# A change to a kernel

A Trainium2 kernel in Tile. Each change is traced through the code before it is run; then its result is given, and at the end why.

## The inputs

From the reference program:

~~~python
D_MODEL = 1024
BATCH = 1
SEQ = 1024
DEPTH = 1
D_MIX = D_MODEL
D_CONV = D_MIX // 2
CONV_GROUPS = 8
CONV_GROUP_DIM = D_CONV // CONV_GROUPS
CONV_WIDTH = 3
GDN_HEADS = 4
GDN_HEAD_DIM = (D_MIX - D_CONV) // GDN_HEADS
GDN_WIDTH = GDN_HEADS * GDN_HEAD_DIM
GDN_CONV_WIDTH = 4
GDN_CHUNK = 64
D_FF = 2816
NORM_EPS = 1e-6
D_IN_PROJ = 3 * D_CONV + 4 * GDN_WIDTH + 2 * GDN_HEADS
kernel_name = 'hybrid_conv_gdn_macaron'
_drawn_inputs = setup_inputs
def setup_inputs(seed: int = 0) -> dict:
    key = jax.random.key(seed)
    ks = jax.random.split(key, 20)
    nrm = lambda k_, shape, fan_in: jax.random.normal(k_, shape, jnp.float32) * (fan_in ** -0.5)
    gain = lambda k_, shape: 1.0 + 0.05 * jax.random.normal(k_, shape, jnp.float32)
    L = DEPTH
    return {
        'x': jax.random.normal(ks[0], (BATCH, SEQ, D_MODEL), jnp.float32),
        'ffn1_norm': gain(ks[1], (L, D_MODEL)),
        'ffn1_w_in': nrm(ks[2], (L, D_MODEL, 2 * D_FF), D_MODEL),
        'ffn1_w_out': nrm(ks[3], (L, D_FF, D_MODEL), D_FF),
        'mix_norm': gain(ks[4], (L, D_MODEL)),
        'w_mix_in': nrm(ks[5], (L, D_MODEL, D_IN_PROJ), D_MODEL),
        'conv_short_w': nrm(ks[6], (L, CONV_WIDTH, D_CONV), CONV_WIDTH),
        'conv_out_norm': gain(ks[7], (L, D_CONV)),
        'gdn_conv_w': nrm(ks[8], (L, GDN_CONV_WIDTH, 3 * GDN_WIDTH), GDN_CONV_WIDTH),
        'gdn_A_log': jnp.log(jax.random.uniform(ks[9], (L, GDN_HEADS), jnp.float32, 1.0, 16.0)),
        'gdn_dt_bias': 1.0 + 0.1 * jax.random.normal(ks[10], (L, GDN_HEADS), jnp.float32),
        'gdn_out_norm': gain(ks[11], (L, GDN_HEAD_DIM)),
        'w_mix_out': nrm(ks[12], (L, D_MIX, D_MODEL), D_MIX),
        'ffn2_norm': gain(ks[13], (L, D_MODEL)),
        'ffn2_w_in': nrm(ks[14], (L, D_MODEL, 2 * D_FF), D_MODEL),
        'ffn2_w_out': nrm(ks[15], (L, D_FF, D_MODEL), D_FF),
        'final_norm': gain(ks[16], (D_MODEL,)),
    }
def setup_inputs(seed=0):
    import zlib
    import numpy as np
    out = dict(_drawn_inputs(seed))
    spreads = {}
    factors = {'gdn_A_log': 3.363, 'gdn_dt_bias': 8.0, 'gdn_out_norm': 3.82, 'ffn2_norm': 3.404}
    for name, (base, spread) in spreads.items():
        noise = np.random.default_rng([zlib.crc32(name.encode()), seed]).standard_normal(out[name].shape)
        drawn = base * np.exp(spread * noise) if base else spread * noise
        out[name] = __import__('jax').numpy.asarray(drawn.astype(out[name].dtype))
    for name, factor in factors.items():
        out[name] = (out[name] * factor).astype(out[name].dtype)
    return out
~~~

## The kernel

This version passes the check below. Parts that the changes do not touch are left out, as marked.

~~~python
from contextlib import ExitStack
import concourse.bass as bass
import concourse.tile as tile
from concourse import mybir
from concourse._compat import with_exitstack
F32 = mybir.dt.float32
F32R = mybir.dt.float32r
AF = mybir.ActivationFunctionType
ALU = mybir.AluOpType
P = 128
D = 1024
T = 1024
KT = D // P
KH = KT // 2
HALF = 512
NH = T // HALF
# ... lines 17 to 19 left out
HEADS = 4
C = 128
NCH = T // C
CPH = NCH // NH
EPS = 1e-6
SLOTS = 56
RAWS = 8
WBUFS = 7
TEMPS = 16
AHEAD_PREP, AHEAD_LOAD = 4, 9
# ... lines 30 to 35 stand in the diff
C_M1 = C_IDB + BLK
C_MB = C_M1 + BLK
C_IND = C_MB + BLK * len(LEVELS)
C_PN = C_IND + 2
C_PP = C_PN + 8
NCONST = C_PP + 8
# ... lines 42 to 50 left out
def tile_hybrid(
    ctx: ExitStack,
    tc: tile.TileContext,
    xT: bass.AP,
    w1_in: bass.AP,
# ... lines 56 to 58 left out
    w_z: bass.AP,
    w_cv: bass.AP,
    w_mo: bass.AP,
    w2_in: bass.AP,
# ... lines 63 to 66 left out
):
    nc = tc.nc
    PS = bass.MemoryType.PSUM
    const = ctx.enter_context(tc.tile_pool(name="const", bufs=1))
    dram = ctx.enter_context(tc.tile_pool(name="dram", bufs=1, space=bass.MemoryType.DRAM))
    wp = ctx.enter_context(tc.tile_pool(name="wp", bufs=1))
    xp = ctx.enter_context(tc.tile_pool(name="xp", bufs=1))
    def slot(dt, name):
        return xp.tile([P, HALF], dt, name=name, tag="s", bufs=SLOTS)
    def raw_tile(name="raw"):
        return wp.tile([P, HALF], F32, name=name, tag="raw", bufs=RAWS)
    def tt_tile(name):
        return wp.tile([P, HALF], F32, name=name, tag="tt", bufs=4)
    def load(src):
        raw = raw_tile()
        tc.keep_in_program_order(nc.sync.dma_start(out=raw, in_=src))
        return raw
    def split(src, alloc, names=("hi", "lo")):
        hi = alloc(F32R, names[0])
        lo = alloc(F32R, names[1])
        tc.keep_in_program_order(nc.scalar.copy(out=hi, in_=src))
        nc.vector.tensor_tensor(out=lo, in0=src, in1=hi.bitcast(F32), op=ALU.subtract)
        return hi, lo
    def wsplit(src):
# ... lines 91 to 106 stand in the diff
        return scope["ps"].tile([P, 512], F32, name=f"ps_{tag}", tag=tag, bufs=bufs)
    def temp(dt, name):
        return temp4(dt, name)[:, 0:HALF]
    def temp4(dt, name):
        return scope["sb"].tile([P, HALF + 4], dt, name=name, tag="t", bufs=scope["temps"])
    vs = const.tile([P, NVEC], F32, name="vs")
    nc.sync.dma_start(out=vs, in_=vec)
    cs = const.tile([P, NCONST], F32, name="cs")
    early = const.tile([P, 1], F32, name="early")
    nc.vector.memset(early, 0.0)
    nc.scalar.activation(out=early, in_=early, func=AF.Square)
# ... lines 118 to 135 left out
    count, queue = [0], []
    def later(n, f):
        queue.append((count[0] + n, f))
    def tick():
        count[0] += 1
        due = [f for n, f in queue if n <= count[0]]
        queue[:] = [e for e in queue if e[0] > count[0]]
        for f in due:
            f()
# ... lines 145 to 153 left out
    class Norm:
        def __init__(self, hh, bank="ps"):
            self.hh, self.acc, self.rb, self.bank, self.waiting = hh, None, None, bank, []
        def square(self, d, eng=None):
            sq = temp(F32, "sq" if self.acc is not None else "nacc")
            nc.scalar.activation(out=sq, in_=self.hh[d], func=AF.Square)
            if self.acc is not None:
                (eng or nc.gpsimd).tensor_tensor(out=self.acc, in0=self.acc, in1=sq, op=ALU.add)
            else:
                self.acc = sq
        def reduce(self):
            cp = psum(self.bank)
            for b in range(4):
                tc.keep_in_program_order(
# ... lines 168 to 170 left out
            nc.vector.tensor_scalar(out=ms, in0=cp[:, 0:4], scalar1=1.0 / D, scalar2=EPS,
                                    op0=ALU.mult, op1=ALU.add)
            self.rs = const.tile([P, 4], F32, name="rs", tag="rs", bufs=4)
            nc.gpsimd.tensor_tensor(out=self.rs, in0=ms, in1=pneg[:, 0:4], op=ALU.pow)
        def spread(self):
            ps = psum(self.bank)
            for b in range(4):
                tc.keep_in_program_order(
                    nc.tensor.matmul(out=ps[:, b * P:(b + 1) * P], lhsT=self.rs[:, b:b + 1].broadcast_to([P, P]),
                                     rhs=ident, start=True, stop=True))
            self.rb = const.tile([P, HALF], F32, name="rb", tag="rb", bufs=2)
            nc.scalar.copy(out=self.rb, in_=ps)
            for f in self.waiting:
                f()
        def after(self, n, m):
            later(n, self.reduce)
            later(n + m, self.spread)
        def then(self, f):
            if self.rb is None:
                self.waiting.append(f)
            else:
                f()
# ... lines 193 to 199 stand in the diff
            hd_ = self.h[0][d]
            xh = slot(F32R, "xh")
            xl = slot(F32R, "xl")
            nc.scalar.activation(out=xh, in_=hd_, func=AF.Copy, scale=self.gain(d))
# ... lines 204 to 238 stand in the diff
                b["S4"][k] = split(s4, slot)
    class Pair:
        def __init__(self, x, norms, srcs, dest, done):
            self.x, self.norms, self.srcs, self.dest, self.done = x, norms, srcs, dest, done
            self.early, self.r, self.t, self.w = False, {}, {}, {}
        def get(self, *names):
            for n in names:
                row, col_ = int(n[1]) - 1, int(n[2]) - 1
                self.r[n] = load(self.srcs[col_][:, row * HALF:(row + 1) * HALF])
        def ready(self, n, src=None):
            self.w[n] = wsplit(self.r[n] if src is None else src)
        def tsum(self, n, p, q, op):
            self.t[n] = tt_tile(n)
            pool_tt(self.t[n], p, q, op)
            self.ready(n, self.t[n])
        def head1(self, first=None):
            self.early = True
            def run():
# ... lines 257 to 263 stand in the diff
                 lambda: self.ready("B21"), lambda: self.get("B21"))
        def body(self):
            r, t = self.r, self.t
            def blocks(n):
                return self.x.b[n]
            def run_p1():
                self.x_ps = psum()
                prod(self.x_ps, self.w.pop("B11"), blocks("A11"), True)
                self.p1 = temp(F32, "p1")
                nc.vector.tensor_tensor(out=self.p1, in0=self.x_ps, in1=self.norms[0].rb, op=ALU.mult)
            def prep_p6():
                t["T1"] = tt_tile("T1")
# ... lines 276 to 283 stand in the diff
                nc.vector.tensor_tensor(out=self.u2, in0=self.y, in1=self.p1, op=ALU.add)
            def run_p5():
                self.z = psum()
                prod(self.z, self.w.pop("T1"), blocks("S1"), True)
            def run_p7():
                prod(self.y, self.w.pop("T3"), blocks("S3"), False)
                u3 = temp(F32, "u3")
                nc.vector.tensor_tensor(out=u3, in0=self.y, in1=self.p1, op=ALU.add)
                nc.vector.tensor_tensor(out=self.dest("C22"), in0=self.z, in1=u3, op=ALU.add)
                self.done("C22")
            def run_p2():
                if not self.early:
                    prod(self.x_ps, self.w.pop("B21"), blocks("A12"), False)
                nc.vector.tensor_tensor(out=self.dest("C11"), in0=self.x_ps, in1=self.norms[0].rb, op=ALU.mult)
                self.done("C11")
            def run_p4():
                prod(self.y, self.w.pop("T4"), blocks("A22"), False)
                nc.vector.tensor_tensor(out=self.dest("C21"), in0=self.y, in1=self.p1, op=ALU.add)
                self.done("C21")
            def run_p3():
                prod(self.z, self.w.pop("B22"), blocks("S4"), False)
                nc.vector.tensor_tensor(out=self.dest("C12"), in0=self.z, in1=self.u2, op=ALU.add)
                self.done("C12")
            early = self.early
            if not early:
                task(run_p1, lambda: self.ready("B11"), lambda: self.get("B11"))
            task(run_p6, prep_p6, lambda: self.get(*["B11"] * early, "B12", "B22"))
            task(run_p5, lambda: self.ready("T1", t["T1"]))
            task(run_p7, lambda: self.tsum("T3", r["B22"], r["B12"], ALU.subtract))
            task(run_p2, None if early else lambda: self.ready("B21"), lambda: self.get("B21"))
            task(run_p4, lambda: self.tsum("T4", r["B21"], t["T2"], ALU.add))
            task(run_p3, lambda: self.ready("B22"))
    def gate_pair(x, norms, w_in, j, gs, store):
        t = {}
        def dest(n):
            t[n] = temp(F32, "g" + n)
            return t[n]
        def done(n):
            if n in ("C11", "C21"):
                nc.scalar.activation(out=t[n], in_=t[n], func=AF.Silu)
            other = {"C11": "C12", "C12": "C11", "C21": "C22", "C22": "C21"}[n]
            if other in t:
                hf = 0 if n in ("C11", "C12") else 1
                g = t["C12"] if hf == 0 else t["C22"]
                nc.vector.tensor_tensor(out=g, in0=g, in1=t["C21" if hf else "C11"], op=ALU.mult)
                gs[j, hf] = g
# ... lines 330 to 336 stand in the diff
            nc.sync.dma_start(out=g_dr[n][k], in_=g)
        def store(j, hf):
            k = j // 2
            if hf == 0:
                put("A11" if j % 2 == 0 else "A12", k, gs[j, 0])
            elif j % 2:
# ... lines 343 to 358 stand in the diff
        return g_dr
    def ffn_out(acc, g_dr, w_out, t1_done, t2_done):
        tsum = {}
        rows = {"B11": (0, 0), "B12": (0, 1), "B21": (1, 0), "B22": (1, 1)}
        def get(n, k):
            row, c = rows[n]
            return load(w_out[2 * k + row][:, c * HALF:(c + 1) * HALF])
        def step(banks, a, b, k, start):
            r, ops = {}, {}
            def loads():
                r["x"] = load(g_dr[a][k])
                for n in {"T1": (), "T3": (), "nT2": ("B11", "B12", "B22"), "T4": ("B21",)}.get(b, (b,)):
                    r[n] = get(n, k)
            def ready():
                if b == "nT2":
                    for n in ("T1", "nT2", "T3"):
                        tsum[n, k] = slot(F32, n)
                    pool_tt(tsum["T1", k], r["B12"], r["B11"], ALU.subtract)
                    pool_tt(tsum["nT2", k], tsum["T1", k], r["B22"], ALU.subtract)
                    pool_tt(tsum["T3", k], r["B22"], r["B12"], ALU.subtract)
                if b == "T4":
                    t = tsum[b, k] = tsum.pop(("nT2", k))
                    pool_tt(t, t, r["B21"], ALU.add)
                ops["x"] = split(r["x"], temp, ("ghi", "glo"))
                ops["w"] = wsplit(tsum[b, k] if b[0] != "B" else r[b])
            def run():
                x, w = ops["x"], ops["w"]
                if start and k == 0:
                    banks[:] = [psum() for _ in range(KH)]
                for d in range(KH):
# ... lines 389 to 391 left out
        def product(banks, a, b, start, *to, then=None, after=None):
            for k in range(NK):
                step(banks, a, b, k, start)
            def add():
# ... lines 396 to 402 left out
                if after is not None:
                    after()
            task(add)
# ... lines 406 to 408 left out
        product(ba, "nS2", "nT2", False, "C21")
        product(bb, "S4", "B22", True, "C12")
        product(ba, "S1", "T1", False, "C12", "C22", after=t1_done)
        product(bb, "S3", "T3", True, "C21", "C22", then=lambda d: t2_done(d + KH))
        product(ba, "A22", "T4", True, "C21", then=t2_done)
    def scoped(stack, name, temps=0):
        scope["sb"] = stack.enter_context(tc.tile_pool(name=name, bufs=1))
        scope["ps"] = stack.enter_context(tc.tile_pool(name=name + "ps", bufs=1, space=PS))
        scope["temps"] = temps
    def residual(src):
        tiles = [[None] * KT for _ in range(NH)]
        def fill():
            for hf in range(NH):
                for d in range(KT):
                    tiles[hf][d] = slot(F32, "h")
                    nc.sync.dma_start(out=tiles[hf][d], in_=src[hf][d])
        return tiles, fill
    h = [[slot(F32, "h") for d in range(KT)] for hf in range(NH)]
    h_dr = [[dram.tile([P, HALF], F32, name=f"h_dr{hf}{d}") for d in range(KT)] for hf in range(NH)]
    with ExitStack() as stack:
        scoped(stack, "f1", TEMPS)
        x = Blocks(h, "ffn1")
        norms = [Norm(h[hf]) for hf in range(NH)]
        firsts = []
        for d in range(KT):
            nc.sync.dma_start(out=h[0][d], in_=xT[0, d])
# ... lines 435 to 453 stand in the diff
        nm = [Norm(acc[hf]) for hf in range(NH)]
        def t1_done():
            for d in range(KT):
                xm.plain1(d)
# ... lines 458 to 466 stand in the diff
        nc.sync.dma_start(out=wba[:, 0:KT, :], in_=w_ba)
        nc.vector.tensor_tensor(out=wba[:, KT:12, :], in0=wba[:, KH:KT, :], in1=wba[:, 0:KH, :], op=ALU.subtract)
        wba2 = const.tile([P, 12, 16], F32R, name="wba2")
        nc.scalar.copy(out=wba2[:, :, 0:8], in_=wba)
        nc.vector.tensor_tensor(out=wba2[:, :, 8:16], in0=wba, in1=wba2[:, :, 0:8].bitcast(F32), op=ALU.subtract)
        ba = const.tile([P, NCH, 8], F32, name="ba")
        def project_ba(hf):
            pb = psum()
            parts = ([(0, "A11"), (KH, "A12")], [(0, "S1"), (KT, "A22")])[hf]
            steps = [(w0 + k, xm.b[n][k][i]) for w0, n in parts for k in range(KH) for i in range(2)]
            for n, (k, v) in enumerate(steps):
# ... lines 478 to 483 stand in the diff
                                    identity=ident[0:16, 0:16])
            ptv = pt[:, 0:16 * CPH].rearrange("p (c e) -> p c e", e=16)
            bl = const.tile([P, CPH, 8], F32, name="bl", tag="bl", bufs=1)
            nc.vector.tensor_copy(out=bl, in_=ptv[:, :, 8:16])
            bah = ba[:, hf * CPH:(hf + 1) * CPH, :]
            if hf == 0:
                nc.vector.tensor_tensor(out=bl, in0=ptv[:, :, 0:8], in1=bl, op=ALU.add)
# ... lines 491 to 496 stand in the diff
            return ap.rearrange("p (c e) -> p c e", e=HEADS)
        beta = small("beta")
        gcol = small("gcol")
        def gates():
            nc.scalar.activation(out=ch(beta), in_=ba[:, :, 0:4], func=AF.Exp, scale=-1.0)
            nc.vector.tensor_scalar(out=beta, in0=beta, scalar1=1.0, scalar2=None, op0=ALU.add)
            nc.vector.reciprocal(out=beta, in_=beta)
            ya = small("ya")
            nc.vector.tensor_tensor(out=ch(ya), in0=ba[:, :, 4:8],
                                    in1=vs[:, V_DT:V_DT + 4].unsqueeze(1).broadcast_to([P, NCH, HEADS]), op=ALU.add)
            ny = small("ny")
            nc.vector.tensor_scalar(out=ny, in0=ya, scalar1=-1.0, scalar2=None, op0=ALU.mult)
            nc.vector.tensor_tensor(out=ny, in0=ny, in1=ya, op=ALU.min)
            nc.scalar.activation(out=ny, in_=ny, func=AF.Exp)
            ealog = small("ealog", 4)
            nc.scalar.activation(out=ealog, in_=vs[:, V_AL:V_AL + 4], func=AF.Exp)
            ut = small("ut")
            nc.vector.tensor_scalar(out=ut, in0=ny, scalar1=2.0, scalar2=None, op0=ALU.add)
            nc.vector.reciprocal(out=ut, in_=ut)
            nc.vector.tensor_tensor(out=ut, in0=ut, in1=ny, op=ALU.mult)
            s2 = small("s2")
            nc.vector.tensor_tensor(out=s2, in0=ut, in1=ut, op=ALU.mult)
            poly = small("poly")
            nc.vector.tensor_scalar(out=poly, in0=s2, scalar1=1.0 / 15, scalar2=1.0 / 13, op0=ALU.mult, op1=ALU.add)
            for n in (11, 9, 7, 5, 3, 1):
                nc.vector.tensor_tensor(out=poly, in0=poly, in1=s2, op=ALU.mult)
                nc.vector.tensor_scalar(out=poly, in0=poly, scalar1=1.0 / n, scalar2=None, op0=ALU.add)
            nc.vector.tensor_tensor(out=poly, in0=poly, in1=ut, op=ALU.mult)
            nc.vector.tensor_scalar(out=ya, in0=ya, scalar1=0.0, scalar2=None, op0=ALU.max)
            nc.vector.scalar_tensor_tensor(out=gcol, in0=poly, scalar=2.0, in1=ya, op0=ALU.mult, op1=ALU.add)
            nc.vector.tensor_scalar(out=gcol, in0=gcol, scalar1=-1.0, scalar2=None, op0=ALU.mult)
            nc.vector.tensor_tensor(out=ch(gcol), in0=ch(gcol),
                                    in1=ealog.unsqueeze(1).broadcast_to([P, NCH, HEADS]), op=ALU.mult)
        qkv_dr = [[dram.tile([P, HEADS, HALF], F32, name=f"qkv_dr{g}{hf}") for hf in range(NH)] for g in range(3)]
        def conv4(n, hf, us):
# ... lines 532 to 534 left out
            else:
                nc.vector.tensor_copy(out=u[:, 0:3], in_=us[0][:, HALF:HALF + 3])
            acc = temp(F32, "cv")
            wc = V_GC + 4 * n
            nc.scalar.activation(out=acc, in_=u[:, 3:HALF + 3], func=AF.Copy, scale=vcol(wc + 3))
            for i in range(3):
                nc.vector.scalar_tensor_tensor(out=acc, in0=u[:, i:i + HALF], scalar=vcol(wc + i), in1=acc,
                                               op0=ALU.mult, op1=ALU.add)
            nc.scalar.activation(out=acc, in_=acc, func=AF.Silu)
            nc.sync.dma_start(out=qkv_dr[n // HEADS][hf][:, n % HEADS, :], in_=acc)
        def qkv_pair(n):
            us = {}
            def dest(name):
                us[name] = temp4(F32, "u")
                return us[name][:, 3:HALF + 3]
            def done(name):
                i = int(name[2]) - 1
                t1, t2 = (us.get(f"C{hf}{i + 1}") for hf in (1, 2))
                if name[1] == "1":
                    conv4(n + i, 0, [t1])
                    if t2 is not None:
                        conv4(n + i, 1, [t1, t2])
                elif t1 is not None:
# ... lines 558 to 577 stand in the diff
    with ExitStack() as stack:
        scoped(stack, "mx")
        mx = scope["sb"]
        rb1 = nm[0].rb
        a21 = []
        for k in range(KH):
            r = tt_tile("h21")
            nc.sync.dma_start(out=r, in_=h_dr[1][k])
            nc.vector.scalar_tensor_tensor(out=r, in0=r, scalar=xm.gain(k), in1=nm[1].rb, op0=ALU.mult, op1=ALU.mult)
            a21.append(split(r, slot))
        xs_all = [xm.b["A11"] + xm.b["A12"], a21 + xm.b["A22"]]
        ring = {n: [slot(F32R if n == "r0" else F32, n) for _ in range(b)]
# ... lines 590 to 592 left out
        def gt_tile(name, bufs=None):
# ... lines 594 to 599 left out
        def per_head(ps, lhs, rhs, start=True, stop=True):
            for t in range(HEADS):
                sl = slice(t * P, (t + 1) * P)
                nc.tensor.matmul(out=ps[:, sl], lhsT=lhs[:, sl], rhs=rhs[:, sl], start=start, stop=stop)
        def flip(src):
            ps = psum("aux")
            for t in range(HEADS):
                sl = slice(t * P, (t + 1) * P)
                nc.tensor.transpose(out=ps[:, sl], in_=src[:, sl], identity=ident)
            return ps
# ... lines 610 to 628 left out
        def small_tile(name, bufs=2):
# ... lines 630 to 641 left out
        def build(c):
# ... lines 643 to 695 left out
            at = dec
# ... lines 697 to 772 left out
        def scan(c):
            hf, ts = c // CPH, slice((c % CPH) * C, (c % CPH + 1) * C)
            kg, qg, v, kd, at, y, gl, bk2, qn, qn2 = chunk.pop(c)
# ... lines 776 to 820 left out
            for t in range(HEADS):
                sl = slice(t * P, (t + 1) * P)
                nc.scalar.activation(out=ot[:, sl], in_=po[:, sl], func=AF.Copy, scale=fac[:, t:t + 1])
# ... lines 824 to 827 left out
            for pr_ in range(2):
                nc.sync.dma_start(out=y_dr[1][hf][pr_][:, :, ts], in_=heads(yt)[:, 2 * pr_:2 * pr_ + 2, :])
            yield
        def conv_norm(acc, t, hf):
            sq = mx.tile([P, HALF], F32, name="sq", tag="cs", bufs=3)
            nc.scalar.activation(out=sq, in_=acc, func=AF.Square)
            def reduce():
                pc2 = psum("mm")
# ... lines 836 to 839 left out
                nc.vector.tensor_scalar(out=ms, in0=pc2[:, 0:8], scalar1=1.0 / 64, scalar2=EPS,
                                        op0=ALU.mult, op1=ALU.add)
                rs = mx.tile([P, 8], F32, name="crs", tag="crs", bufs=2)
                nc.gpsimd.tensor_tensor(out=rs, in0=ms, in1=pneg[:, 0:8], op=ALU.pow)
                later(6, lambda: scale(rs))
            def scale(rs):
                rw = mx.tile([P, HALF], F32, name="rw", tag="cs", bufs=3)
                nc.scalar.copy(out=rw.rearrange("p (e i) -> p e i", i=64), in_=along(rs, 64))
                rb = psum("mm")
                for b in range(4):
                    nc.tensor.matmul(out=rb[:, b * P:(b + 1) * P], lhsT=rw[:, b * P:(b + 1) * P],
                                     rhs=ident, start=True, stop=True)
                nc.vector.scalar_tensor_tensor(out=acc, in0=acc, scalar=vcol(V_CO + t), in1=rb,
# ... lines 853 to 868 stand in the diff
                    wk, ks = w[k // KH], slice(k % KH * P, (k % KH + 1) * P)
                    mm3(ps, wk[0][:, ks], wk[1][:, ks], *xs_all[hf][k], k == 0, k == KT - 1)
                    if k < KT - 1:
                        yield
                evac(hf, ps)
                yield
        def z_steps():
            for t in range(HEADS):
                def evac(hf, ps):
                    s = mx.tile([P, HALF], F32, name="s", tag="cs", bufs=3)
                    if hf == 0:
                        nc.vector.tensor_tensor(out=s, in0=ps, in1=rb1, op=ALU.mult)
                    nc.scalar.activation(out=s, in_=ps if hf else s, func=AF.Silu)
                    nc.sync.dma_start(out=z_dr[hf][:, t, :], in_=s)
                yield from unit_steps(evac)
            z_done.append(True)
        def conv_steps():
            rb2 = slot(F32, "rb2")
            nc.gpsimd.tensor_tensor(out=rb2, in0=rb1, in1=rb1, op=ALU.mult)
            for t in range(4):
                ccs, us, accs = [], [], []
                def evac_c(hf, ps):
                    cc = mx.tile([P, HALF], F32, name="cc", tag="cs", bufs=3)
                    if hf == 0:
                        nc.vector.tensor_tensor(out=cc, in0=ps, in1=rb2, op=ALU.mult)
                    else:
                        nc.scalar.copy(out=cc, in_=ps)
                    ccs.append(cc)
                def evac_h(hf, ps):
                    u = mx.tile([P, HALF + 4], F32, name="u", tag="halo", bufs=2)
                    if hf == 0:
                        nc.vector.memset(u[:, 0:2], 0.0)
                    else:
                        nc.vector.tensor_copy(out=u[:, 0:2], in_=us[0][:, HALF:HALF + 2])
                    nc.vector.tensor_tensor(out=u[:, 2:HALF + 2], in0=ps, in1=ccs[hf], op=ALU.mult)
                    us.append(u)
                    wc = V_CS + 3 * t
                    acc = mx.tile([P, HALF], F32, name="acc", tag="acc", bufs=3)
                    nc.scalar.activation(out=acc, in_=u[:, 2:HALF + 2], func=AF.Copy, scale=vcol(wc + 2))
                    for i in range(2):
                        nc.vector.scalar_tensor_tensor(out=acc, in0=u[:, i:i + HALF], scalar=vcol(wc + i), in1=acc,
                                                       op0=ALU.mult, op1=ALU.add)
                    if hf == 0:
                        nc.gpsimd.tensor_tensor(out=acc, in0=acc, in1=rb1, op=ALU.mult)
                    accs.append(acc)
                def evac_b(hf, ps):
                    nc.vector.tensor_tensor(out=accs[hf], in0=ps, in1=accs[hf], op=ALU.mult)
# ... lines 916 to 922 stand in the diff
        rest = others()
        owed = [0.0]
        def pump(n):
            owed[0] += n
            while owed[0] >= 1:
                owed[0] -= 1
                next(rest, None)
        def drive(main, side, n_main, n_side):
            more = side is not None
            for n, _ in enumerate(main):
                pump(n_main)
                if more and n % 2 == 1:
                    more = next(side, 0) is None
                    pump(n_side)
            if side is not None:
                for _ in side:
                    pump(n_side)
        drive(build(0), None, *PACE[0])
        for c in range(1, NCH):
# ... lines 942 to 952 stand in the diff
        norms2 = [Norm(h2[hf]) for hf in range(NH)]
        def mix_out(part, hf):
            ys, ws, w = [], [], {}
            def loads(u):
                if u == 0:
                    ys[:] = [load(y_dr[part][hf][k // 2][:, k % 2, :]) for k in range(4)]
                w[u] = [load(w_mo[part, u][:, i * HALF:(i + 1) * HALF]) for i in range(2)]
            def ready(u):
# ... lines 961 to 973 stand in the diff
                    hn = h2[hf][d]
                    nc.vector.tensor_tensor(out=hn, in0=ps, in1=hn, op=ALU.add)
                    if part == 1:
                        if hf == 0:
# ... lines 978 to 991 stand in the diff
        def scale_out(hf):
            for d in range(KT):
                a = acc[hf][d]
                if d % 2 == 0:
                    nc.scalar.activation(out=a, in_=a, func=AF.Copy, scale=vcol(V_N["final"] + d))
                    nc.gpsimd.tensor_tensor(out=a, in0=a, in1=last[hf].rb, op=ALU.mult)
                else:
                    nc.vector.scalar_tensor_tensor(out=a, in0=a, scalar=vcol(V_N["final"] + d), in1=last[hf].rb,
                                                   op0=ALU.mult, op1=ALU.mult)
                (nc.scalar if hf and d % 2 else nc.sync).dma_start(out=out[hf, d], in_=a)
        def out_t1():
            for d in range(KT):
                last[0].square(d)
            last[0].after(30, 4)
            last[0].then(lambda: scale_out(0))
        ffn_out(acc, g_dr, w2_out, out_t1, lambda d: last[1].square(d, nc.vector))
        run_tasks()
# ... lines 1009 to 1011 left out
        while queue:
            tick()
def _constants(np):
# ... lines 1015 to 1018 left out
    for b in LEVELS:
        cols.append(np.where(((e // b) % 2 == 1) & (f // b == e // b - 1), -1.0, 0.0))
    cols.append(a[:, None] // 64 == np.arange(2)[None, :])
    cols.append(np.full((P, 8), -0.5))
    cols.append(np.where(np.arange(8) < HEADS, 0.5, -0.5)[None, :] + np.zeros((P, 8)))
    return np.concatenate([np.asarray(c, np.float32) for c in cols], axis=1)
def kernel(**inputs):
# ... lines 1026 to 1032 left out
    def w_in(w):
# ... lines 1034 to 1052 left out
        "w_z": col_tiles(wm[:, 3072:3584]),
        "w_cv": col_tiles(wm[:, 0:1536]),
# ... lines 1055 to 1062 left out
    args = [nc.dram_tensor(k, v.shape, mybir.dt.from_np(v.dtype), kind="ExternalInput").ap()
# ... lines 1064 to 1070 left out
~~~

## The check

Each version is built for the chip and then run in the instruction-level simulator with its race detector on. The run must end, and the outputs must be finite and agree with the reference within bounds. A version can fail by a data race, a semaphore race, a deadlock, NaN or inf, wrong values, a read of memory that it has not written, or a refusal by the build. The simulator fills memory that was never written with NaN and refuses most reads of bytes that still belong to an earlier tile. Tile gives a tile its slot at its first write; tiles of one tag take their slots in the order in which the code first writes them, while other ready work may be reordered; a deadlock over slots is found when the kernel is built.

## Change 1, to the kernel above

~~~diff
--- before.py
+++ after.py
@@ -30,6 +30,7 @@
 BLK = 32
 NB = C // BLK
 LEVELS = (2, 4, 8, 16)
+EARLY = 4
 PACE = ((3.5, 0.0), (2.1, 0.2))
 C_ID, C_LE, C_GT, C_ONE = 0, 128, 256, 384
 C_IDB = 512
@@ -91,16 +92,23 @@
         return split(src, lambda dt, name: wp.tile([P, HALF], dt, name=name, tag=name, bufs=WBUFS), ("whi", "wlo"))
     def pool_tt(out, in0, in1, op):
         tc.keep_in_program_order(nc.gpsimd.tensor_tensor(out=out, in0=in0, in1=in1, op=op))
-    tasks = []
+    tasks, done_to = [], [0, 0, 0]
     def task(run=None, prep=None, load=None):
         tasks.append((load, prep, run))
-    def run_tasks():
-        n = len(tasks)
-        for i in range(-AHEAD_LOAD, n):
-            for stage, at in ((0, i + AHEAD_LOAD), (1, i + AHEAD_PREP), (2, i)):
-                if 0 <= at < n and tasks[at][stage] is not None:
-                    tasks[at][stage]()
-        del tasks[:]
+    def run_tasks(to=None, between=None):
+        to = len(tasks) if to is None else to
+        while done_to[2] < to:
+            stage = 2
+            if done_to[1] < min(done_to[2] + AHEAD_PREP + 1, len(tasks)):
+                stage = 0 if done_to[0] < min(done_to[1] + AHEAD_LOAD - AHEAD_PREP + 1, len(tasks)) else 1
+            f = tasks[done_to[stage]][stage]
+            done_to[stage] += 1
+            if f is not None:
+                f()
+            if stage < 2:
+                continue
+            if between is not None:
+                between()
     scope = {}
     def psum(tag="ps"):
         bufs = {"ps": 8, "mm": 4, "aux": 4}[tag]
@@ -193,7 +201,7 @@
     class Blocks:
         def __init__(self, h, which):
             self.h, self.g = h, V_N[which]
-            self.b = {}
+            self.b, self.s1 = {}, []
         def gain(self, d):
             return vcol(self.g + d)
         def plain1(self, d):
@@ -204,35 +212,42 @@
             nc.vector.scalar_tensor_tensor(out=xl, in0=hd_, scalar=self.gain(d), in1=xh.bitcast(F32),
                                            op0=ALU.mult, op1=ALU.subtract)
             self.b.setdefault("A11" if d < KH else "A12", []).append((xh, xl))
-        def normed(self, hf, d, rb):
-            hd_ = self.h[hf][d]
-            nc.vector.scalar_tensor_tensor(out=hd_, in0=hd_, scalar=self.gain(d), in1=rb,
-                                           op0=ALU.mult, op1=ALU.mult)
+        def norm1(self, rb):
+            for d in range(KT):
+                hd_ = self.h[0][d]
+                nc.vector.scalar_tensor_tensor(out=hd_, in0=hd_, scalar=self.gain(d), in1=rb,
+                                               op0=ALU.mult, op1=ALU.mult)
+        def begin2(self, k):
+            h2 = self.h[1]
+            nc.scalar.activation(out=h2[k], in_=h2[k], func=AF.Copy, scale=self.gain(k))
+            s1 = temp(F32, "s1")
+            nc.vector.scalar_tensor_tensor(out=s1, in0=h2[k + KH], scalar=self.gain(k + KH), in1=h2[k],
+                                           op0=ALU.mult, op1=ALU.add)
+            self.s1.append(s1)
         def sums(self, norms):
-            h, b = self.h, self.b
-            for d in range(KT):
-                self.normed(0, d, norms[0].rb)
+            h, b, rb = self.h, self.b, norms[1].rb
             for n in ("S1", "nS2", "S3", "S4", "A22"):
                 b[n] = [None] * KH
-            s1s, s2s = [], []
+            s2s = []
             for k in range(KH):
-                self.normed(1, k, norms[1].rb)
-                self.normed(1, k + KH, norms[1].rb)
-                s1 = temp(F32, "s1")
-                pool_tt(s1, h[1][k], h[1][k + KH], ALU.add)
+                s1 = self.s1[k]
+                nc.vector.tensor_tensor(out=s1, in0=s1, in1=rb, op=ALU.mult)
                 s2 = temp(F32, "s2")
                 nc.vector.tensor_tensor(out=s2, in0=h[0][k], in1=s1, op=ALU.subtract)
                 b["nS2"][k] = split(s2, slot)
-                s1s.append(s1)
                 s2s.append(s2)
             for k in range(KH):
-                b["S1"][k] = split(s1s[k], slot)
+                b["S1"][k] = split(self.s1[k], slot)
+                pool_tt(h[1][k], h[1][k], rb, ALU.mult)
             for k in range(KH):
                 s3 = temp(F32, "s3")
                 pool_tt(s3, h[0][k], h[1][k], ALU.subtract)
                 b["S3"][k] = split(s3, slot)
             for k in range(KH):
-                b["A22"][k] = split(h[1][k + KH], slot)
+                x22 = h[1][k + KH]
+                nc.vector.scalar_tensor_tensor(out=x22, in0=x22, scalar=self.gain(k + KH), in1=rb,
+                                               op0=ALU.mult, op1=ALU.mult)
+                b["A22"][k] = split(x22, slot)
             for k in range(KH):
                 s4 = temp(F32, "s4")
                 pool_tt(s4, h[0][k + KH], s2s[k], ALU.add)
@@ -257,7 +272,12 @@
                 self.x_ps = psum()
                 prod(self.x_ps, self.w.pop("B11"), self.x.b["A11"], True)
                 self.p1 = temp(F32, "p1")
-                nc.scalar.copy(out=self.p1, in_=self.x_ps)
+                norm = self.norms[0]
+                if norm.rb is not None:
+                    nc.vector.tensor_tensor(out=self.p1, in0=self.x_ps, in1=norm.rb, op=ALU.mult)
+                else:
+                    nc.scalar.copy(out=self.p1, in_=self.x_ps)
+                    norm.then(lambda: pool_tt(self.p1, self.p1, norm.rb, ALU.mult))
             task(run, lambda: self.ready("B11", first), None if first is not None else lambda: self.get("B11"))
         def head2(self):
             task(lambda: prod(self.x_ps, self.w.pop("B21"), self.x.b["A12"], False),
@@ -276,8 +296,6 @@
                 pool_tt(t["T1"], r["B12"], r["B11"], ALU.subtract)
                 self.tsum("T2", t["T1"], r["B22"], ALU.subtract)
             def run_p6():
-                if self.early:
-                    pool_tt(self.p1, self.p1, self.norms[0].rb, ALU.mult)
                 self.y = psum()
                 prod(self.y, self.w.pop("T2"), blocks("nS2"), True)
                 self.u2 = temp(F32, "u2")
@@ -330,7 +348,7 @@
                 store(j, hf)
         return Pair(x, norms, (w_in[j, 0], w_in[j, 1]), dest, done)
     G_BLOCKS = ("A11", "A12", "A22", "S1", "nS2", "S3", "S4")
-    def ffn_in(x, norms, w_in, n_early, firsts=None, name="f"):
+    def ffn_in(x, norms, w_in, n_early, firsts=None, name="f", also={}):
         gs = {}
         g_dr = {n: [dram.tile([P, HALF], F32, name=f"{name}{n}{k}") for k in range(NK)] for n in G_BLOCKS}
         def put(n, k, g):
@@ -343,16 +361,27 @@
                 put("A22", k, gs[j, 1])
             if j % 2 and (j, 0) in gs and (j, 1) in gs:
                 a11, a12, a21, a22 = gs[j - 1, 0], gs[j, 0], gs[j - 1, 1], gs[j, 1]
-                s = {n: temp(F32, n) for n in ("S1", "nS2", "S3", "S4")}
-                for n, (p, q, op) in {"S1": (a21, a22, ALU.add), "nS2": (a11, s["S1"], ALU.subtract),
-                                      "S3": (a11, a21, ALU.subtract), "S4": (a12, s["nS2"], ALU.add)}.items():
-                    pool_tt(s[n], p, q, op)
+                s = {}
+                def make(n, p, q, op):
+                    s[n] = temp(F32, n)
+                    pool_tt(s[n], p, q if q is not None else s[{"nS2": "S1", "S4": "nS2"}[n]],
+                            op)
                     put(n, k, s[n])
+                for i, args in enumerate((("S1", a21, a22, ALU.add), ("nS2", a11, None, ALU.subtract),
+                                          ("S3", a11, a21, ALU.subtract), ("S4", a12, None, ALU.add))):
+                    later(8 + 5 * i, lambda args=args: make(*args))
         pairs = [gate_pair(x, norms, w_in, j, gs, store) for j in range(NJ)]
+        n = 0
         for i, p in enumerate(pairs[:n_early]):
             p.head1(firsts[i] if firsts and i < len(firsts) else None)
+            if n in also:
+                task(prep=also[n])
+            n += 1
         for p in pairs[:n_early]:
             p.head2()
+            if n in also:
+                task(prep=also[n])
+            n += 1
         task(lambda: x.sums(norms))
         for p in pairs:
             p.body()
@@ -435,19 +464,25 @@
             if d % 2 == 0:
                 firsts.append(load(w1_in[d // 2, 0][:, 0:HALF]))
         nc.sync.dma_start(out=cs, in_=cst)
-        for d in range(KT):
-            nc.sync.dma_start(out=h[1][d], in_=xT[1, d])
-        for d in range(KT):
-            x.plain1(d)
-        for d in range(KT):
-            norms[0].square(d, nc.vector)
-        norms[0].after(16, 4)
-        def second():
+        def t1_rest():
             for d in range(KT):
-                norms[1].square(d, nc.vector)
-        later(20, second)
-        norms[1].after(25, 4)
-        g_dr = ffn_in(x, norms, w1_in, 4, firsts, name="f1")
+                norms[0].square(d, nc.vector)
+            norms[0].after(24, 4)
+            norms[0].then(lambda: x.norm1(norms[0].rb))
+        def t2_load():
+            for k in range(KH):
+                for d in (k, k + KH):
+                    nc.sync.dma_start(out=h[1][d], in_=xT[1, d])
+        def t2_start():
+            for k in range(KH):
+                for d in (k, k + KH):
+                    norms[1].square(d, nc.vector)
+                x.begin2(k)
+            norms[1].after(20, 4)
+        task(prep=lambda: x.plain1(0))
+        g_dr = ffn_in(x, norms, w1_in, 6, firsts, name="f1",
+                      also={0: lambda: [x.plain1(d) for d in range(1, 4)], 2: lambda: [x.plain1(d) for d in range(4, 8)],
+                            4: t1_rest, 5: t2_load, 7: t2_start})
         acc, fill = residual([[xT[hf, d] for d in range(KT)] for hf in range(NH)])
         task(fill)
         xm = Blocks(acc, "mix")
@@ -458,9 +493,12 @@
                 nm[0].square(d)
                 nc.sync.dma_start(out=h_dr[0][d], in_=acc[0][d])
             nm[0].after(30, 4)
+            nm[0].then(lambda: xm.norm1(nm[0].rb))
         def t2_done(d):
             nm[1].square(d)
             nc.sync.dma_start(out=h_dr[1][d], in_=acc[1][d])
+            if d < KH:
+                xm.begin2(d)
         ffn_out(acc, g_dr, w1_out, t1_done, t2_done)
         task(lambda: nm[1].after(6, 4))
         wba = const.tile([P, 12, 8], F32, name="wba")
@@ -478,6 +516,8 @@
                 nc.tensor.matmul(out=pb[0:16, :], lhsT=wba2[:, k, :], rhs=v, start=(n == 0), stop=(n == len(steps) - 1))
             bas = temp(F32, "bas")
             nc.scalar.copy(out=bas[0:16], in_=pb[0:16, :])
+            later(10, lambda: finish_ba(hf, bas))
+        def finish_ba(hf, bas):
             pt = psum()
             for c in range(CPH):
                 nc.tensor.transpose(out=pt[:, c * 16:(c + 1) * 16], in_=bas[0:16, c * C:(c + 1) * C],
@@ -491,6 +531,7 @@
                 nc.vector.tensor_tensor(out=bah, in0=bl, in1=along(nm[0].rs, 8), op=ALU.mult)
             else:
                 nc.vector.tensor_tensor(out=bah, in0=ptv[:, :, 0:8], in1=bl, op=ALU.add)
+                gates()
         def small(name, n=NCH * HEADS):
             return const.tile([P, n], F32, name=name, tag=name)
         def ch(ap):
@@ -558,20 +599,30 @@
                     conv4(n + i, 1, [t1, t2])
             return Pair(xm, nm, (w_qkv[n], w_qkv[n + 1]), dest, done)
         pairs = [qkv_pair(n) for n in (4, 6, 0, 2, 8, 10)]
-        for p in pairs[:3]:
+        for p in pairs[:EARLY]:
             p.head1()
-        for p in pairs[:3]:
+        for p in pairs[:EARLY]:
             p.head2()
         task(lambda: xm.sums(nm))
-        def with_ba():
-            project_ba(0)
-            project_ba(1)
-            gates()
         for i, p in enumerate(pairs):
             p.body()
-            if i == 0:
-                task(with_ba)
-        run_tasks()
+            if i == 1:
+                task(lambda: project_ba(0))
+            if i == 2:
+                task(lambda: project_ba(1))
+        order = [w_z[t] for t in range(HEADS)] + [w_cv[i * 4 + t] for t in range(4) for i in (1, 2, 0)]
+        loaded, ahead = [], []
+        def load_unit():
+            if order:
+                src = order.pop(0)
+                loaded.append([load(src[:, i * HALF:(i + 1) * HALF]) for i in range(2)])
+        def get_unit():
+            if loaded:
+                ahead.append([wsplit(r) for r in loaded.pop(0)])
+        n_qkv = len(tasks)
+        task(None, get_unit, load_unit)
+        task(None, None, load_unit)
+        run_tasks(n_qkv)
     z_dr = [dram.tile([P, HEADS, HALF], F32, name=f"z_dr{hf}") for hf in range(NH)]
     y_dr = [[[dram.tile([P, 2, HALF], F32, name=f"y_dr{part}{hf}{pr}") for pr in range(2)]
              for hf in range(NH)] for part in range(2)]
@@ -853,16 +904,11 @@
                                                op0=ALU.mult, op1=ALU.mult)
                 nc.sync.dma_start(out=y_dr[0][hf][t // 2][:, t % 2, :], in_=acc)
             later(4, reduce)
-        order = [w_z[t] for t in range(HEADS)] + [w_cv[i * 4 + t] for t in range(4) for i in (1, 2, 0)]
-        ahead, z_done = [], []
-        def get_unit():
-            src = order.pop(0)
-            raws = [load(src[:, i * HALF:(i + 1) * HALF]) for i in range(2)]
-            ahead.append([wsplit(r) for r in raws])
+        z_done = []
         def unit_steps(evac):
             w = ahead.pop(0)
-            if order:
-                get_unit()
+            load_unit()
+            get_unit()
             for hf in range(NH):
                 ps = psum("mm")
                 for k in range(KT):
@@ -916,7 +962,6 @@
                     conv_norm(accs[hf], t, hf)
                 for evac in (evac_c, evac_h, evac_b):
                     yield from unit_steps(evac)
-        get_unit()
         def others():
             yield from z_steps()
             yield from conv_steps()
@@ -942,11 +987,6 @@
             drive(build(c), scan(c - 1), *PACE[1])
         for _ in rest:
             pass
-        drive(scan(NCH - 1), None, 0, 0)
-        while queue:
-            tick()
-    with ExitStack() as stack:
-        scoped(stack, "f2", TEMPS)
         h2 = [[None] * KT for _ in range(NH)]
         h2_dr = [[dram.tile([P, HALF], F32, name=f"h2_dr{hf}{d}") for d in range(KT)] for hf in range(NH)]
         x2 = Blocks(h2, "ffn2")
@@ -961,13 +1001,14 @@
                 if u == 0:
                     ys[:] = [split(y, slot) for y in ys]
                 w[u] = [wsplit(r) for r in w[u]]
+                if part == 0:
+                    for d in (2 * u, 2 * u + 1):
+                        h2[hf][d] = slot(F32, "h2")
+                        tc.keep_in_program_order(nc.scalar.dma_start(out=h2[hf][d], in_=h_dr[hf][d]))
             def run(u):
                 for dd in range(2):
                     d = 2 * u + dd
-                    if part == 0:
-                        hn = h2[hf][d] = slot(F32, "h2")
-                        nc.sync.dma_start(out=hn, in_=h_dr[hf][d])
-                    ps = psum()
+                    ps = psum("ps" if part else "mm")
                     for k in range(4):
                         wk, sl = w[u][k // 2], slice((k % 2 * 2 + dd) * P, (k % 2 * 2 + dd + 1) * P)
                         mm3(ps, wk[0][:, sl], wk[1][:, sl], *ys[k], k == 0, k == 3)
@@ -978,14 +1019,33 @@
                             x2.plain1(d)
                         norms2[hf].square(d)
                         nc.sync.dma_start(out=h2_dr[hf][d], in_=hn)
+                        if hf == 1 and d >= KH:
+                            x2.begin2(d - KH)
             for u in range(4):
                 task(lambda u=u: run(u), lambda u=u: ready(u), lambda u=u: loads(u))
             if part == 1:
                 task(lambda: norms2[hf].after(6, 4))
-        for part in range(2):
-            for hf in range(NH):
-                mix_out(part, hf)
-        g_dr = ffn_in(x2, norms2, w2_in, 3, name="f2")
+                if hf == 0:
+                    norms2[0].then(lambda: x2.norm1(norms2[0].rb))
+        run_tasks()
+        final_scan = scan(NCH - 1)
+        for n in range(12):
+            tick()
+            if n % 4 == 3:
+                next(final_scan)
+        mix_out(0, 0)
+        mix_out(0, 1)
+        n_mix = len(tasks)
+        mix_out(1, 0)
+        run_tasks(n_mix, lambda: next(final_scan, None))
+        for _ in final_scan:
+            pass
+        mix_out(1, 1)
+        while queue:
+            tick()
+    with ExitStack() as stack:
+        scoped(stack, "f2", TEMPS)
+        g_dr = ffn_in(x2, norms2, w2_in, EARLY, name="f2")
         acc, fill = residual(h2_dr)
         task(fill)
         last = [Norm(acc[hf]) for hf in range(NH)]
~~~

### Trace

1. Hunks, in order.
 - `EARLY = 4` is added.
 - `run_tasks` becomes resumable (`done_to`, `to`, `between`).
 - `Blocks` gets `norm1`, `begin2` and a list `s1` (temp tag "t"); `sums` is rewritten.
 - `head1` multiplies p1 by `rb` now or through `then`; `run_p6` loses that multiply.
 - `store` delays S1..S4 by 8, 13, 18 and 23 ticks.
 - `ffn_in` inserts `also` tasks; ffn1 starts 6 pairs early.
 - `finish_ba` and `gates` are delayed, and `project_ba` moves to bodies 1 and 2.
 - Unit weights for mx are loaded from the task list.
 - mix_out part 0 moves into scope "mx" with bank tag "mm", interleaved with the last scan; h2 loads move to the scalar queue.

2. Scheduler. Loads lead preps by at most 6 tasks (`done_to[1] + 9 - 4 + 1`), and preps run up to task `done_to[2] + 4`. The old loop had load i+9 before prep i+4, which is the same lead. `tasks` is never cleared, but `done_to` persists, so no task runs twice.

3. ffn1 task order: 0 plain1(0); 1 head1(0); 2 plain1(1..3); 3, 4 heads; 5 plain1(4..7); 6, 7 heads; 8 t1_rest; 9 head1(5); 10 t2_load; 11, 12 head2; 13 t2_start; 14–17 head2; 18 sums. Is A11 complete at run 1? Prep 2 is done before run 0, so yes. A12 comes at prep 5, before run 11.

4. Can `sums` see `rb` as None? t2_start is prepped before run 9. Seven products follow before run 18, and `norms[1].after(20, 4)` needs 24 ticks. The body of `prod` is left out. The old code needed 29 ticks in eight products, hence about four per product or more, and seven give 28. For norms[0], t1_rest is prepped before run 4: ten products remain against 28 ticks. Both spreads precede `sums`, and `norm1` is fired by the first.

5. Values of the rewritten sums. `begin2` leaves h2[k]·gain and s1 = h2[k+KH]·gain + h2[k]·gain; `sums` multiplies by rb, giving S1. nS2 = A11 − S1, then h[1][k]·rb gives A21, used only afterwards by `pool_tt(s3, ...)`. x22 gets gain and rb before its split, and S4 = A12 + nS2. These are the old quantities.

6. Do in-place scalings spoil a raw reader? In t2_start both squares precede `x.begin2(k)`. In t2_done the square and the h_dr store precede `xm.begin2(d)`, and S3/T3 delivers d+KH before A22/T4 delivers d. In mix_out the square and h2_dr store of d−KH come earlier in the same loop. `norm1` on h[0] follows plain1, squares and stores. Tile orders each overwrite after those recorded reads.

7. p1: without `rb`, `norm.then` registers one multiply and spread fires it before `sums` runs, hence before run_p6. With `rb`, the multiply happens at evacuation. Each p1 is scaled exactly once.

8. PSUM in ffn1: six x_ps banks, plus one transient for reduce or spread, gives 7 of 8. At body 0, y and z make 8; p2, p4 and p3 then free x_ps, y and z. Body 1 again needs two, with five x_ps left. No allocation waits on its own successor.

9. Temps, 16 slots. During ffn1 sums: 6 p1 + 4 s1 + 4 s2 = 14. Splitting S1 frees four before s3 and s4 start. After pair 1: 4 p1 + 4 gates + S1 + u2 and u3 is 11. By S4 a22, a21 and a11 have been freed, while pair 2 adds up to four gate tiles; that stays below 16. The qkv part has only four p1.

10. Delayed puts: can ffn_out load g_dr before it is written? The last S4 is made 23 ticks after pair 21. D_FF gives NK = 11 steps per product. The opening products stand in left-out lines; C11 needs A11 and A12 first, so the nS2 loads for k = 10 are emitted some twenty steps in. A11 and A12 are put at once by `store`. At the four ticks or so per step implied by step 4, the writes come well before the loads.

11. `finish_ba`: hf 0 is queued a body ahead of hf 1, and three more bodies follow the second, so `gates()` and `psum()` tag "ps" run within scope f1. `ba` halves 0 and 1 are both written before `gates` reads them, and beta and gcol are created before run_tasks.

12. Units: the two tail tasks load units 0 and 1 and split unit 0 as lookahead of `run_tasks(n_qkv)`. In `unit_steps` each call pops one, loads one and splits one; the guards `if order` and `if loaded` cover the end. Sixteen units give 16 pops. Weight slots: 2 in use plus 2 ahead, of 7.

13. y_dr[0] was formerly complete after flushing the queue; now twelve ticks precede mix_out(0, 0). conv_norm needs 4 + 6 = 10, and `rest` is exhausted earlier, so every store is emitted before the loads. `next(final_scan)` runs three times without a default; most of scan's yields are left out. mix_out(1, 0) reads y_dr[1][0] from chunks 0..3, while the last scan writes half 1. mix_out(1, 1) is added only after `for _ in final_scan`.

14. Scope: lookahead for part 1 in mx performs only loads and splits from wp and xp. Its `temp`, "ps" banks and Norm calls are in `run`, reached in f2. `while queue: tick()` empties the queue before the switch.

15. Slots "s", 56: in mx xs_all holds 32, rb2 one, and the ring takes some of the rest (its counts are left out). After `rest`, 33 can be freed. Mix needs 16 h2 plus at most two sets of ys, 16: 32. In f2: h2 16 + plain 16 + ys 16 = 48. The ring need not be released for the scan to progress. The "mm" bank of a mix run is evacuated within that run, as it holds none across a yield.

16. The scalar h2 DMA lies between SBUF and DRAM, and its reader `in1=hn` is tracked. The Trainium skill gives ScalarE-issued DMA the same hardware path as SyncE, and requires a completion wait for ordering, which Tile inserts. The GpSimd additions touch only SBUF tiles.

17. Weighing: no fault follows from the printed lines. The riskiest new access is the y_dr[0] load after a shortened flush, closed by `for n in range(12): tick()` against ten ticks. Residual risk lies in slot order around the interleaved scan and in left-out tick counts. The forecast is a pass.

Verdict before the run: it passes the check (chance of passing: 80 in 100).

### Result

The version passed the check. It also gave the right result on a Trainium2 chip.

## Why change 1 passed

A near version deadlocked:

~~~text
DeadlockException: Deadlock detected!
Tile raw_11778 (needed by I-11779, InstDMACopy from kernel.py::83) is waiting for a slot of tag 'raw' (without tag= or offset=, a tile's tag is its name) of pool 'wp' (bufs=8); all of that tag's slots are held by raw_11566, raw_11568, raw_11582, raw_11584, raw_11650, raw_11652, raw_11694, raw_11696.
If the tiles on a line above must be live at the same time, raise bufs= for their tag or give some of them another tag.
  line 1128, in kernel: with _tile.TileContext(nc) as tc:
~~~

From that version to this one:

~~~diff
--- before.py
+++ after.py
@@ -995,11 +995,9 @@
             ys, ws, w = [], [], {}
             def loads(u):
-                if u == 0 and part == 0:
+                if u == 0:
                     ys[:] = [load(y_dr[part][hf][k // 2][:, k % 2, :]) for k in range(4)]
                 w[u] = [load(w_mo[part, u][:, i * HALF:(i + 1) * HALF]) for i in range(2)]
             def ready(u):
                 if u == 0:
-                    if part == 1:
-                        ys[:] = [load(y_dr[part][hf][k // 2][:, k % 2, :]) for k in range(4)]
                     ys[:] = [split(y, slot) for y in ys]
                 w[u] = [wsplit(r) for r in w[u]]
@@ -1040,8 +1038,8 @@
         n_mix = len(tasks)
         mix_out(1, 0)
-        mix_out(1, 1)
         run_tasks(n_mix, lambda: next(final_scan, None))
         for _ in final_scan:
             pass
+        mix_out(1, 1)
         while queue:
             tick()
~~~

The easiest place to break was the eight-slot `raw` tag, shared by the y loads and the weight loads. The printed rule is that tiles of one tag are first written in the order the code writes them.

Here `loads(0)` issues four y tiles, then two weight tiles. `loads(1)` adds two, which makes eight. Later loads wait, but `ready(0)` splits the y tiles and `w[0]`, all already loaded, so slots come free.

The near version loaded part 1's y tiles inside `ready(0)`. `run_tasks` lets loads lead by up to six tasks, so all four units' weights, 4 × 2 = 8 raws, are loaded first. The same window reaches unit 0 of `mix_out(1, 1)`, whose two weight loads are issued just before `ready(0)` of `mix_out(1, 0)`. Those two loads, and the y loads behind them, then need a slot. `ready(0)` places the y split before `wsplit`, and `keep_in_program_order` holds the scalar copies to that order, so no weight raw is freed. The message fits: eight holders and a waiting load from one helper. The message does not name the half; by this order the holders are the weights of `mix_out(1, 0)`, and the load that waits is the first weight of `mix_out(1, 1)`, with the y loads behind it.

Moving the y load earlier needs `y_dr[1][1]` written first. `mix_out(1, 1)` now follows `for _ in final_scan`, so lookahead cannot reach those loads before the scan's stores are emitted. The failure of an early load is not run.

The trace in hindsight. The forecast was right. Step 13 decided the data order: "`mix_out(1, 1)` is added only after `for _ in final_scan`". That order keeps the y load in `loads` behind the scan's stores.

The slot count was missed. Steps 14 and 15 pass over the lookahead loads and count tag "s", but no step counts the eight `raw` slots: 4 y + 2 + 2 weights fill them, and the y tiles are first to be split.

Steps 4 and 10 rested on a guess of about four ticks per product, since the tick calls are left out; step 9's later temp count and step 13's scan yields also lean on left-out lines. The pass settles those doubts for this build.

To carry over. When a load moves between the lookahead stage and the prepare stage of a task pipeline, recount its tag's slots in code order: tiles loaded ahead must not fill every slot while their release waits behind the moved load. Check too that the earlier load's source is already written in the code.
